# A change to a kernel

A Trainium2 kernel in raw Bass. Each change is traced through the code before it is run; then its result is given, and at the end why.

## The inputs

From the reference program:

~~~python
D_MODEL = 1024
BATCH = 1
SEQ = 512
DEPTH = 1
CTX_LEN = 256
GRID_W = 64
ROPE_BASE = 10000.0
NORM_EPS = 1e-6
DA_HEADS = 4
DA_QK_DIM = 64
DA_V_DIM = 2 * DA_QK_DIM
DA_WIDTH = DA_HEADS * DA_V_DIM
Q_BLOCK = 128
GLA_HEADS = 4
GLA_K_DIM = 64
GLA_V_DIM = 128
GLA_WIDTH = GLA_HEADS * GLA_V_DIM
GLA_GATE_RANK = 16
GLA_GATE_TAU = 16.0
GLA_CHUNK = 64
MIX_WIDTH = DA_WIDTH + GLA_WIDTH
IN_PROJ_SIZES = (DA_HEADS * 2 * DA_QK_DIM, DA_HEADS * 2 * DA_QK_DIM, DA_WIDTH,
                 GLA_HEADS * GLA_K_DIM, GLA_HEADS * GLA_K_DIM, GLA_WIDTH, GLA_WIDTH,
                 GLA_GATE_RANK, GLA_GATE_RANK)
IN_PROJ_DIM = sum(IN_PROJ_SIZES)
N_GROUPS = 4
EXPERTS_PER_GROUP = 8
N_EXPERTS = N_GROUPS * EXPERTS_PER_GROUP
TOP_K = 2
EXPERT_HIDDEN = 512
DISPATCH_BLOCK = 128
DEPTH_2 = 2
D_FF = 2816
FFN_RES_SCALE = 0.5
A_HEADS = 8
A_HEAD_DIM = 64
A_PATTERNS = ((128, 1), (512, 4), (2048, 16))
A_BLOCK = 128
B_HEADS = 4
B_HEAD_DIM = 128
B_CONV = 4
B_CHUNK = 64
C_GROUPS = 4
def setup_inputs(seed=0):
    out = dict(first_inputs(seed))
    for name, value in second_inputs(seed + 1).items():
        if name != "x":
            out[name + "_2"] = value
    return out
def setup_inputs(seed=0):
    import zlib
    import numpy as np
    out = dict(_drawn_inputs(seed))
    spreads = {}
    factors = {'norm_mix_g': 3.892,
     'da_lambda': 6.947,
     'da_subln_g': 36.155,
     'gla_gate_b': 3.247,
     'gla_norm_g': 8.0,
     'router_group_b': 44.168,
     'router_expert_b': 29.824,
     'odd_conv_b_2': 3.826,
     'odd_d_skip_2': 9.578,
     'norm_ffn_g': 8.0}
    for name, (base, spread) in spreads.items():
        noise = np.random.default_rng([zlib.crc32(name.encode()), seed]).standard_normal(out[name].shape)
        drawn = base * np.exp(spread * noise) if base else spread * noise
        out[name] = jnp.asarray(drawn.astype(out[name].dtype))
    for name, factor in factors.items():
        out[name] = (out[name] * factor).astype(out[name].dtype)
    return out
~~~

## The kernel

This version passes the check below. Parts that the changes do not touch are left out, as marked.

~~~python
from contextlib import ExitStack
import numpy as np
import concourse.bass as bass
from concourse import mybir
from concourse.alu_op_type import AluOpType as ALU
F32 = mybir.dt.float32
F32R = mybir.dt.float32r
I32 = mybir.dt.int32
U32 = mybir.dt.uint32
ACT = mybir.ActivationFunctionType
AX = mybir.AxisListType
P = 128
BANK = 512
EPS = 1e-6
D = 1024
KD = D // P
SEQ = 512
CTX = 256
NT = SEQ // P
NC = CTX // P
ALL = NT + NC
CHUNK = 64
NEG = -1e30
class Stage(ExitStack):
# ... lines 25 to 32 stand in the diff
        return sem
    def block(self):
        return self.enter_context(self.nc.Block())
    def __exit__(self, *error):
        done = super().__exit__(*error)
        low = high = None
        for n in sorted(self.sems) + [None]:
            if n is not None and high is not None and n == high + 1:
                high = n
                continue
            if low is not None:
                self.nc.gpsimd.sem_clear(range(low, high + 1))
            low = high = n
# ... lines 46 to 53 left out
def constants():
# ... lines 55 to 78 left out
    tok = np.arange(SEQ)
# ... lines 80 to 85 left out
    at, cols, data = {}, 0, []
    for name, a in parts.items():
        a = np.ascontiguousarray(a, dtype=np.float32)
        at[name] = (cols, a.shape[1])
# ... lines 90 to 92 left out
CONST_DATA, CONST_AT = constants()
class Core:
    def __init__(self, nc, args, es):
        self.nc, self.a = nc, args
        self.table = es.enter_context(nc.sbuf_tensor("const_table", [P, CONST_DATA.shape[1]], F32))
        self.x = es.enter_context(nc.sbuf_tensor("x_tokens", [P, NT, D], F32))
        self.gains = es.enter_context(nc.sbuf_tensor("norm_gain_cols", [P, 2 * 6 * KD], F32))
        self.rs = es.enter_context(nc.sbuf_tensor("x_inverse_rms", [P, NT], F32))
        self.ps = es.enter_context(nc.psum_tensor("psum_banks", [P, 8, BANK], F32))
        self.expert_rows = self.scratch("expert_rows", [N_BLOCKS * P, D])
        self.scattered = es.enter_context(nc.semaphore("rows_scattered"))
        self.experts_in = es.enter_context(nc.semaphore("first_experts_in"))
        self.gathered = es.enter_context(nc.semaphore("rows_gathered"))
    def c(self, name):
        at, n = CONST_AT[name]
        return self.table[:, at:at + n]
    def norm_gain(self, layer, n):
        at = (layer * 6 + n) * KD
        return self.gains[:, at:at + KD]
    def scratch(self, name, shape, dt=F32):
        return self.nc.dram_tensor(name, shape, dt, kind="Internal").ap()
def load_all(k, name, loads):
    with Stage(k.nc, name) as s:
        loaded = s.sem("loaded")
        block = s.block()
        @block.sync
        def _(sp):
# ... lines 120 to 179 stand in the diff
    with Stage(nc, name) as s:
        junk = s.sb("junk", [P, 2, width])
        ss = s.sb("ss", [P, n]) if sums is None else sums
        rs = s.sb("rs", [P, n])
        squares, root, chain = s.sem("squares"), s.sem("root"), s.sem("chain")
        block = s.block()
        @block.scalar
        def _(eng):
            for g, (src, _) in enumerate(groups if sums is None else []):
                if g > 1:
                    eng.wait_ge(squares, g - 1)
                nc.scalar.activation(junk[:, g % 2, :], src, ACT.Square, accum_out=ss[:, g:g + 1]).then_inc(squares, 1)
            eng.wait_ge(chain, 1)
            nc.scalar.activation(rs[:], ss[:], ACT.Sqrt).then_inc(root, 1)
            eng.wait_ge(chain, 2)
            for g in range(1, n, 2):
                nc.scalar.activation(groups[g][1], groups[g][0], ACT.Copy, scale=rs[:, g:g + 1])
        @block.vector
        def _(v):
            link = in_order(v, chain)
            if sums is None:
                v.wait_ge(squares, n)
            link(nc.vector.tensor_scalar(ss[:], ss[:], 1.0 / width, eps, ALU.mult, ALU.add))
            v.wait_ge(root, 1)
            link(nc.vector.reciprocal(rs[:], rs[:]))
            for g in range(0, n, 2):
                nc.vector.tensor_scalar(groups[g][1], groups[g][0], rs[:, g:g + 1], None, ALU.mult)
class Split:
    def __init__(self, high, low):
# ... lines 209 to 216 stand in the diff
    return nc.tensor.matmul(out, lhs.low, rhs.high, start=False, stop=stop, skip_group_check=True)
def load_ahead(sp, loads, loaded):
    for dst, src in loads:
        sp.dma_start(dst, src).then_inc(loaded, 16)
    if loads:
        sp.wait_ge(loaded, 16 * len(loads))
def turn(k, name, jobs, tiles, ahead=()):
    nc = k.nc
    cols = tiles * P
    split = isinstance(jobs[0][1], Split)
    with Stage(nc, name) as s:
        turned, out_v, out_s = s.sem("turned"), s.sem("out_v"), s.sem("out_s")
        whole_ok = s.sem("whole_ok")
        whole = s.sb("whole", [P, 2, cols]) if split and jobs[0][3] is not None else None
        ahead_in = s.sem("ahead_in")
        block = s.block()
        @block.sync
        def _(sp):
            load_ahead(sp, ahead, ahead_in)
        @block.tensor
        def _(pe):
            for i, (sources, _, _, _) in enumerate(jobs):
# ... lines 239 to 245 left out
                    last = nc.tensor.transpose(k.ps[:, i % 8, t * P:(t + 1) * P], src, k.c("ident"))
                last.then_inc(turned, 1)
        @block.vector
        def _(v):
            for i in range(0, len(jobs), 1 if split else 2):
                _, dst, gain, shift = jobs[i]
                bank = k.ps[:, i % 8, 0:cols]
                if split:
                    v.wait_ge(out_s, i + 1)
                    high = dst.high.bitcast(F32)
                    if shift is not None:
                        nc.vector.tensor_scalar(whole[:, i % 2, :], bank, gain, shift, ALU.mult, ALU.add).then_inc(whole_ok, 1)
                        v.wait_ge(whole_ok, i + 1)
                        nc.vector.tensor_tensor(dst.low, whole[:, i % 2, :], high, ALU.subtract).then_inc(out_v, 1)
                    elif gain is not None:
                        nc.vector.scalar_tensor_tensor(out=dst.low, in0=bank, scalar=gain, in1=high, op0=ALU.mult,
                                                       op1=ALU.subtract).then_inc(out_v, 1)
                    else:
                        nc.vector.tensor_tensor(dst.low, bank, high, ALU.subtract).then_inc(out_v, 1)
                    continue
                v.wait_ge(turned, i + 1)
# ... lines 267 to 270 left out
                else:
                    nc.vector.tensor_scalar(dst, bank, gain, shift, ALU.mult, ALU.add).then_inc(out_v, 1)
        @block.scalar
        def _(eng):
            for i in range(0 if split else 1, len(jobs), 1 if split else 2):
                _, dst, gain, shift = jobs[i]
                eng.wait_ge(turned, i + 1)
                nc.scalar.activation(dst.high if split else dst, k.ps[:, i % 8, 0:cols], ACT.Identity,
                                     bias=0.0 if shift is None else shift,
                                     scale=1.0 if gain is None else gain).then_inc(out_s, 1)
CHUNK_COLS = 256
class Conv:
    def __init__(self, taps, bias, at, tiles):
        self.taps, self.bias, self.at, self.tiles = taps, bias, at, tiles
    def tap(self, n, tile):
        return self.taps[:, bass.ds(tile + (n * self.tiles + self.at), 1)]
    def shift(self, tile):
        return 0.0 if self.bias is None else self.bias[:, bass.ds(tile + self.at, 1)]
def first_chunk(raw, w_dram, first=0):
    return [(raw[:], w_dram.rearrange("(k p) n -> p k n", p=P)[:, :, first:first + CHUNK_COLS])]
def project(k, name, x, w_dram, parts, raw=None, k_tiles=KD):
    nc = k.nc
    wv = w_dram.rearrange("(k p) n -> p k n", p=P)
    chunks = sum(part[1] for part in parts) // CHUNK_COLS
    convolved = any(len(part) > 4 for part in parts)
    with Stage(nc, name) as s:
# ... lines 297 to 300 left out
        w_in, high_ok, low_ok, mm = s.sem("w_in"), s.sem("high_ok"), s.sem("low_ok"), s.sem("mm")
        free_v, free_s = s.sem("bank_free_v"), s.sem("bank_free_s")
        if convolved:
            late = s.sb("late", [P, 2, SEQ + 3])
            acc = s.sb("acc", [P, 2, SEQ])
            cleared, tapped, silu_ok = s.sem("cleared"), s.sem("tapped"), s.sem("silu_ok")
        block = s.block()
# ... lines 308 to 435 left out
def by_tokens(dst, at=0):
# ... lines 437 to 447 left out
        high_ok, low_ok = s.sem("high_ok"), s.sem("low_ok")
        block = s.block()
        @block.scalar
        def _(eng):
            nc.scalar.activation(dst.high, src, ACT.Copy).then_inc(high_ok, 1)
        @block.vector
        def _(v):
            v.wait_ge(high_ok, 1)
            nc.vector.tensor_tensor(dst.low, src, dst.high.bitcast(F32), ALU.subtract).then_inc(low_ok, 1)
DA_H, DA_QK, DA_V = 4, 64, 128
GLA_H, GLA_K, GLA_V, RANK = 4, 64, 128, 16
GLA_QK = GLA_H * GLA_K
TAU = 16.0
KEYS = SEQ + CTX
# ... lines 462 to 464 left out
    table = k.c("rope").rearrange("p (t n) -> p t n", t=NT)
# ... lines 466 to 481 left out
    first = 3 * 512 + 2 * GLA_QK + 2 * 512
# ... lines 483 to 486 left out
        low = s.sb("low", [2 * RANK + 1, KEYS])
        na = s.sb("na", [P, ALL, 2 * GLA_QK])
        w_in_sem, cleared, mm, low_ok = s.sem("w_in"), s.sem("cleared"), s.sem("mm"), s.sem("low_ok")
        exped, w_high, w_low = s.sem("exped"), s.sem("w_high"), s.sem("w_low")
        zmm, zc, nab, lg, gd = s.sem("z_mm"), s.sem("z_copied"), s.sem("neg_abs"), s.sem("log"), s.sem("g_done")
        tiles = list(enumerate(rotated))
        turns = [(s.sb(f"rope_a{n}", [P, 2, 512]), s.sb(f"rope_b{n}", [P, 2, 512]),
                  s.sem(f"rope_products{n}"), s.sem(f"rope_ok{n}")) for n in range(2)]
        block = s.block()
        @block.gpsimd
        def _(pool):
            rope(k, pool, nc.gpsimd, tiles[0:2], *turns[0])
# ... lines 499 to 554 left out
        mm, bc, dd, ee, out = s.sem("mm"), s.sem("b_copied"), s.sem("diff_ok"), s.sem("exps"), s.sem("out")
        block = s.block()
# ... lines 557 to 593 left out
        mm, chain = s.sem("mm"), s.sem("chain")
        cleared = s.sem("cleared")
        block = s.block()
# ... lines 597 to 627 left out
    orders = [scan_order(d) for d in range(2)]
# ... lines 629 to 631 left out
        block = s.block()
# ... lines 633 to 677 left out
        def _(eng):
            for t in range(NT):
                eng.wait_ge(used, 2 * t + 2)
                first = 4 + 2 * (t % 2)
                nc.scalar.activation(out(t).rearrange("p (h b n) -> p b h n", b=2, h=2),
                                     k.ps[:, first:first + 2, 0:2 * P].rearrange("p b (h n) -> p b h n", h=2),
                                     ACT.Copy).then_inc(copied, 1)
def diff_attention(k, q_t, k_t, vals, lam_rows, lambda_init, out, zeroed):
    nc = k.nc
    scale = DA_QK ** -0.5
# ... lines 688 to 690 left out
    with Stage(nc, "diff_attn") as s:
# ... lines 692 to 701 left out
        comb, turned, a_in, pv, outc = s.sem("combined"), s.sem("turned"), s.sem("a_t_in"), s.sem("pv"), s.sem("out")
        block = s.block()
        @block.gpsimd
        def _(pool):
            nc.gpsimd.memset(zeros[:], 0.0).then_inc(zeros_ok, 1)
        @block.sync
        def _(sp):
            groups = zeroed.rearrange("(g t p) d -> g p t d", p=P, t=3)
            sp.wait_ge(zeros_ok, 1)
            for n in range(groups.shape[0]):
                sp.dma_start(groups[n], zeros[:]).then_inc(zeros_out, 16)
            sp.wait_ge(zeros_out, 16 * groups.shape[0])
# ... lines 714 to 744 left out
                        last = nc.tensor.transpose(k.ps[:, 4 + b, col * P:(col + 1) * P], a[:, u % 2, q * P:(q + 1) * P], k.c("ident"))
# ... lines 746 to 749 left out
        def _(eng):
            eng.wait_ge(lam_ok, 2)
            nc.scalar.activation(lam[:, 2:4], lam[:, 0:2], ACT.Exp).then_inc(lam_exp, 1)
            for u in range(U + 1):
                if u < U:
                    for m in range(2):
# ... lines 756 to 759 left out
                        nc.scalar.activation(p[:, u % 2, m, :], banks(m), ACT.Exp, bias=mx[:, n:n + 1], scale=scale,
                                             accum_out=den[:, n:n + 1]).then_inc(soft, 1)
                if u:
# ... lines 763 to 766 left out
                    nc.scalar.activation(at_[:, w % 2, :], k.ps[:, 4:6, :].rearrange("p b n -> p (b n)")[:, 0:KEYS],
                                         ACT.Copy).then_inc(a_in, 1)
        @block.vector
        def _(v):
# ... lines 771 to 778 left out
            def maxima(u):
                for m in range(2):
# ... lines 781 to 783 left out
                    nc.vector.tensor_scalar(mx[:, n:n + 1], mx[:, n:n + 1], -scale, None, ALU.mult).then_inc(biased, 1)
# ... lines 785 to 789 left out
            for u in range(U):
# ... lines 791 to 795 left out
                if u >= 2:
                    v.wait_ge(turned, u - 1)
# ... lines 798 to 803 left out
def norm_heads(k, name, x, groups, width, mult=None, eps=EPS):
    nc = k.nc
    with Stage(nc, name) as s:
        sq = s.sb("sq", [P, groups, width])
        ss, rs = s.sb("ss", [P, groups]), s.sb("rs", [P, groups])
        squared, chain, root = s.sem("squared"), s.sem("chain"), s.sem("root")
        block = s.block()
        @block.scalar
        def _(eng):
            nc.scalar.activation(sq[:], x, ACT.Square).then_inc(squared, 1)
            eng.wait_ge(chain, 2)
            nc.scalar.activation(rs[:], ss[:], ACT.Sqrt).then_inc(root, 1)
        @block.vector
        def _(v):
# ... lines 818 to 821 left out
            v.wait_ge(root, 1)
# ... lines 823 to 826 left out
def silu_rows(k, name, parts):
    nc = k.nc
    with Stage(nc, name) as s:
        done = s.sem("done")
        block = s.block()
        @block.scalar
        def _(eng):
            for x in parts:
                nc.scalar.activation(x, x, ACT.Silu).then_inc(done, 1)
# ... lines 836 to 839 left out
        block = s.block()
        @block.vector
        def _(v):
            link = in_order(v, chain)
            factor = gain.unsqueeze(1).to_broadcast([P, NT, D])
            link(nc.vector.tensor_tensor(y, y, factor, ALU.mult))
            link(nc.vector.tensor_tensor(k.x[:], k.x[:], y, ALU.add))
def first_mixer(k, es, mod_rows):
    nc, a = k.nc, k.a
    w_in = a["w_in"][0]
    q_dec = [[None] * 2 for _ in range(2)]
# ... lines 851 to 877 stand in the diff
            (3 * 512, 2 * GLA_QK, feature_units([(0, 512), (512, 256)]), by_features(qk_t))])
        gates(k, h_t, w_in, a["gla_gate_w2"][0], a["gla_gate_b"][0], g, [tok[:, NC + t, 0:1024] for t in range(NT)])
    y = sb(outer, "mix", [P, NT, D])
    da_v = tok[:, :, 2 * 512:3 * 512]
    gla_v = tok[:, :, 3 * 512:4 * 512]
    with ExitStack() as st:
        q_t, k_t = sb(st, "q_t", [P, DA_H, SEQ]), sb(st, "k_t", [P, DA_H, KEYS])
        lam_rows = sb(st, "lam_rows", [P, 4, DA_QK])
        load_all(k, "lam_in", [(lam_rows[:], a["da_lambda"].to_broadcast([P, 4, DA_QK]))])
        turn(k, "turn_qk", [([tok[:, NC + t, i * P:(i + 1) * P] for t in range(NT)],
                             q_t[:, i, :] if i < 4 else k_t[:, i - 4, CTX:KEYS], None, None) for i in range(8)], NT)
        turn(k, "turn_kc", [([tok[:, t, (4 + i) * P:(5 + i) * P] for t in range(NC)],
                             k_t[:, i, 0:CTX], None, None) for i in range(4)], NC)
        diff_attention(k, q_t, k_t, da_v, lam_rows, 0.8 - 0.6, lambda t: y[:, t, 0:512],
                       k.expert_rows)
    with ExitStack() as st:
# ... lines 894 to 929 left out
def scale_gain(k, name, pairs):
# ... lines 931 to 933 left out
        block = s.block()
        @block.vector
        def _(v):
            for scale, gain in pairs:
                nc.vector.scalar_tensor_tensor(out=scale, in0=scale, scalar=1.0, in1=gain, op0=ALU.add,
                                               op1=ALU.mult).then_inc(done, 1)
# ... lines 940 to 943 left out
        block = s.block()
        @block.vector
        def _(v):
            nc.vector.tensor_scalar(x, x, factor, None, ALU.mult).then_inc(done, 1)
GROUPS, PER_GROUP = 4, 8
N_E = GROUPS * PER_GROUP
# ... lines 950 to 954 left out
def narrow_projection(k, name, h, w_rows, bias, n, out):
    nc = k.nc
    with Stage(nc, name) as s:
# ... lines 958 to 960 left out
        mm, lt_ok, turned = s.sem("mm"), s.sem("biased"), s.sem("turned")
        block = s.block()
# ... lines 963 to 970 left out
                last = nc.tensor.transpose(k.ps[:, 1, t * n:(t + 1) * n], lt[:, t * P:(t + 1) * P], k.c("ident")[0:n, 0:n])
            last.then_inc(turned, 1)
        @block.scalar
        def _(eng):
            nc.scalar.activation(w.high[:], w_rows[:], ACT.Copy).then_inc(w_high, 1)
        @block.vector
        def _(v):
            v.wait_ge(w_high, 1)
            nc.vector.tensor_tensor(w.low[:], w_rows[:], w.high[:].bitcast(F32), ALU.subtract).then_inc(w_low, 1)
            v.wait_ge(mm, 1)
            nc.vector.tensor_scalar(lt[:], k.ps[0:n, 0, :], bias, None, ALU.add).then_inc(lt_ok, 1)
            v.wait_ge(turned, 1)
            nc.vector.tensor_copy(out, k.ps[:, 1, 0:NT * n].rearrange("p (t n) -> p t n", t=NT))
def route(k, logits, weights, dest, block_e):
    nc = k.nc
    with Stage(nc, "route") as s:
# ... lines 987 to 995 left out
        both, pos = small("both", NT, N_E), small("pos", NT, N_E)
# ... lines 997 to 1001 left out
        first = s.sb("first", [P, N_E])
# ... lines 1003 to 1006 left out
        chain, exps, mm = s.sem("chain"), s.sem("exps"), s.sem("mm")
        ready, both_ok = s.sem("ready"), s.sem("both_ok")
        block = s.block()
        @block.scalar
        def _(eng):
            eng.wait_ge(ready, 1)
            nc.scalar.activation(ge[:], ge[:], ACT.Exp).then_inc(exps, 1)
            eng.wait_ge(ready, 2)
            nc.scalar.activation(top[1][:], top[1][:], ACT.Exp).then_inc(exps, 1)
        @block.tensor
        def _(pe):
            pe.wait_ge(both_ok, 1)
            rhs = both[:].rearrange("p t e -> p (t e)")
            nc.tensor.matmul(k.ps[:, 0, 0:NT * N_E], k.c("before"), rhs, start=True, stop=True)
            nc.tensor.matmul(k.ps[:, 1, 0:NT * N_E], k.c("ones"), rhs, start=True, stop=True).then_inc(mm, 1)
# ... lines 1022 to 1094 left out
        block = s.block()
        @block.gpsimd
        def _(pool):
            for t in range(NT):
                for i in range(TOP):
                    n = t * TOP + i
                    pool.indirect_dma_start(out=table, out_offset=bass.IndirectOffsetOnAxis(ap=dest[:, n:n + 1], axis=0),
                                            in_=rows[:, t, :], in_offset=None).then_inc(out, 16)
            pool.wait_ge(out, 16 * NT * TOP)
# ... lines 1104 to 1107 left out
        block = s.block()
        @block.gpsimd
        def _(pool):
            for n in range(NT * TOP):
                pool.indirect_dma_start(out=rows[:, n, :], out_offset=None, in_=table,
                                        in_offset=bass.IndirectOffsetOnAxis(ap=dest[:, n:n + 1], axis=0)).then_inc(loaded, 16)
            pool.wait_ge(loaded, 16 * NT * TOP)
# ... lines 1115 to 1118 left out
        block = s.block()
        @block.sync
        def _(sp):
            for e in range(2):
                for slot, w, rows in zip(slots, weights, (KD, KD, HT)):
                    sp.dma_start(slot[:, e], expert_weights(w, e, rows)).then_inc(k.experts_in, 16)
# ... lines 1125 to 1139 left out
        gu_in, d_in, x_in, y_out = ([s.sem(f"{n}{j}") for j in range(2)] for n in ("gate_up_in", "down_in", "x_in", "y_out"))
        x_turned, xt_ok, gate_mm, up_mm, silu_ok, h_ok = (s.sem(n) for n in ("x_turned", "xt_ok", "gate_mm", "up_mm", "silu_ok", "h_ok"))
        h_turned, ht_ok, down_mm, y_ok = (s.sem(n) for n in ("h_turned", "ht_ok", "down_mm", "y_ok"))
        block = s.block()
# ... lines 1144 to 1176 left out
                    last = nc.tensor.transpose(k.ps[:, q // 4, (q % 4) * P:(q % 4 + 1) * P], x[:, j, q::KD], k.c("ident"))
# ... lines 1178 to 1189 left out
                    last = nc.tensor.transpose(k.ps[:, 4, c * P:(c + 1) * P], hh[:, c::HT], k.c("ident"))
# ... lines 1191 to 1272 left out
        junk = s.sb("junk", [P, 2, D])
        rs = s.sb("rs", [P, NT])
        row0, both, scaled, added = s.sem("row0"), s.sem("both"), s.sem("gated"), s.sem("added")
        squares, mean, root, inverse, x_ok = (s.sem(n) for n in ("squares", "mean", "root", "inverse", "x_ok"))
        block = s.block()
# ... lines 1278 to 1324 left out
def rows_affine(k, name, x, gain, shift=None):
# ... lines 1326 to 1328 left out
        block = s.block()
        @block.vector
        def _(v):
            link = in_order(v, chain)
            link(nc.vector.tensor_tensor(x, x, gain.unsqueeze(1).to_broadcast([P, NT, D]), ALU.mult))
            if shift is not None:
                link(nc.vector.tensor_tensor(x, x, shift.unsqueeze(1).to_broadcast([P, NT, D]), ALU.add))
# ... lines 1336 to 1339 left out
    table = k.expert_rows
    def sb(stack, name, shape, dt=F32):
        return stack.enter_context(nc.sbuf_tensor(name, shape, dt))
    outer = es.enter_context(ExitStack())
# ... lines 1344 to 1351 left out
        h_t = split_sb(st, nc, "h2_t", [P, KD, SEQ])
        rows = sb(st, "mod_rows2", [P, 3, D])
# ... lines 1354 to 1377 left out
        rows = sb(st, "expert_rows_sb", [P, NT * TOP, D])
# ... lines 1379 to 1392 left out
        buf = s.sb("rows", [P, P])
        loaded, turned, done = s.sem("loaded"), s.sem("turned"), s.sem("done")
        block = s.block()
        @block.sync
        def _(sp):
            at = 0
            for src, dst in rows:
                sp.dma_start(buf[at:at + dst.shape[1], :], src).then_inc(loaded, 16)
                at += dst.shape[1]
        @block.tensor
        def _(pe):
            pe.wait_ge(loaded, 16 * len(rows))
            nc.tensor.transpose(k.ps[:, 0, 0:total], buf[0:total, :], k.c("ident")[0:total, 0:total]).then_inc(turned, 1)
        @block.vector
        def _(v):
            v.wait_ge(turned, 1)
            at = 0
            for _, dst in rows:
                nc.vector.tensor_copy(dst, k.ps[:, 0, at:at + dst.shape[1]]).then_inc(done, 1)
                at += dst.shape[1]
# ... lines 1413 to 1424 left out
        whole = s.sb("whole", [P, 2, SEQ])
        w_in = [s.sem(f"w_in{j}") for j in range(2)]
        w_high, w_low, gate_mm, up_mm = s.sem("w_high"), s.sem("w_low"), s.sem("gate_mm"), s.sem("up_mm")
        silu_ok, whole_ok, h_high, h_low = s.sem("silu_ok"), s.sem("whole_ok"), s.sem("h_high"), s.sem("h_low")
        down_mm, done = s.sem("down_mm"), s.sem("done")
        block = s.block()
# ... lines 1431 to 1555 left out
        xn = s.sb("xn", [P, NT, D])
        scaled_v, scaled_s, turned = s.sem("scaled_v"), s.sem("scaled_s"), s.sem("turned")
        high_ok, low_ok = s.sem("high_ok"), s.sem("low_ok")
        ahead_in = s.sem("ahead_in")
        block = s.block()
        @block.sync
        def _(sp):
            load_ahead(sp, ahead, ahead_in)
        @block.tensor
        def _(pe):
            for t in range(NT):
                pe.wait_ge(scaled_s if t % 2 else scaled_v, t // 2 + 1)
                for i in range(KD):
                    last = nc.tensor.transpose(k.ps[:, i, t * P:(t + 1) * P], xn[:, t, i * P:(i + 1) * P], k.c("ident"))
                    if t == NT - 1:
                        last.then_inc(turned, 1)
        @block.scalar
        def _(eng):
            for t in range(1, NT, 2):
                nc.scalar.activation(xn[:, t, :], k.x[:, t, :], ACT.Copy, scale=k.rs[:, t:t + 1]).then_inc(scaled_s, 1)
            for i in range(KD):
                eng.wait_ge(turned, i + 1)
                nc.scalar.activation(u.high[:, i, :], k.ps[:, i, :], ACT.Copy, scale=gain[:, i:i + 1]).then_inc(high_ok, 1)
# ... lines 1579 to 1590 left out
        junk, part = s.sb("junk", [P, 2, D]), s.sb("part", [P, 2, D])
        rs = s.sb("rs", [P, NT])
        gain_in, turned, squares, mean, root = (s.sem(n) for n in ("gain_in", "turned", "squares", "mean", "root"))
        inverse, product_ok, x_ok, x_mean, x_root = (s.sem(n) for n in ("inverse", "product", "x_ok", "x_mean", "x_root"))
        block = s.block()
        @block.sync
        def _(sp):
            sp.dma_start(gain[:], everywhere(gain_row)).then_inc(gain_in, 16)
# ... lines 1599 to 1651 left out
def ffn(k, name, layer, which):
    nc, a = k.nc, k.a
    nw = a["norm_w_2"][layer]
    first = 4 * which
    w_gate, w_up, w_down = (a[w][layer, which] for w in ("ffn_w_gate_2", "ffn_w_up_2", "ffn_w_down_2"))
    with ExitStack() as st:
        raw = st.enter_context(nc.sbuf_tensor(f"{name}_raw", [P, 2, 2 * KD * P], F32))
# ... lines 1659 to 1672 left out
        block = s.block()
        @block.vector
        def _(v):
            nc.vector.scalar_tensor_tensor(out=na[:], in0=x, scalar=-1.0, in1=x, op0=ALU.mult, op1=ALU.min).then_inc(negated, 1)
            v.wait_ge(logged, 1)
            nc.vector.scalar_tensor_tensor(out=out, in0=x, scalar=0.0, in1=na[:], op0=ALU.max, op1=ALU.add).then_inc(done, 1)
        @block.scalar
        def _(eng):
            eng.wait_ge(negated, 1)
            nc.scalar.activation(na[:], na[:], ACT.Exp).then_inc(exped, 1)
            eng.wait_ge(exped, 1)
            nc.scalar.activation(na[:], na[:], ACT.Ln, bias=1.0).then_inc(logged, 1)
WIN_H, WIN_D = 8, 64
# ... lines 1686 to 1688 left out
    scale = WIN_D ** -0.5
# ... lines 1690 to 1696 left out
        inverse, scaled, turned, pt_in = s.sem("inverse"), s.sem("scaled"), s.sem("turned"), s.sem("pt_in")
        pv, copied = s.sem("pv"), s.sem("copied")
        score_banks = (0, 1, 6)
        block = s.block()
# ... lines 1701 to 1728 left out
                    last = nc.tensor.transpose(k.ps[:, 2 + u % 2, q * P:(q + 1) * P], p[:, u % 2, q * P:(q + 1) * P], k.c("ident"))
# ... lines 1730 to 1785 left out
def unit_columns(k, x_t, scales, eps=EPS):
# ... lines 1787 to 1790 left out
        squared, summed, chain, root = s.sem("squared"), s.sem("summed"), s.sem("chain"), s.sem("root")
        block = s.block()
        @block.tensor
        def _(pe):
            for i in range(n):
                pe.wait_ge(squared, i + 1)
                if i >= 2:
                    pe.wait_ge(chain, 3 * (i - 2) + 1)
                nc.tensor.matmul(k.ps[:, i % 2, :], k.c("ones"), sq[:, i % 2, :], start=True, stop=True).then_inc(summed, 1)
# ... lines 1800 to 1823 left out
        mm, chain, done = s.sem("mm"), s.sem("chain"), s.sem("done")
        sub = s.sem("sub")
        block = s.block()
# ... lines 1827 to 1835 left out
        def _(v):
            link = in_order(v, chain)
            v.wait_ge(mm, 1)
            link(nc.vector.tensor_copy(cum, k.ps[:, 0, 0:n]))
            link(nc.vector.tensor_copy(last, k.ps[:, 1, 0:n]))
            nc.vector.tensor_tensor(rest, last, cum, ALU.subtract).then_inc(sub, 1)
        @block.scalar
        def _(eng):
            eng.wait_ge(chain, 1)
            nc.scalar.activation(exps, cum, ACT.Exp).then_inc(done, 1)
            nc.scalar.activation(ends, k.ps[:, 2:4, 0:n], ACT.Exp).then_inc(done, 1)
            eng.wait_ge(sub, 1)
            nc.scalar.activation(rest, rest, ACT.Exp).then_inc(done, 1)
def delta_pairs(k, q_t, k_t, g, beta, cum, a_t, qk_t, q_dec):
    nc = k.nc
    H, W = DELTA_H, DELTA_H * P
    with Stage(nc, "delta_pairs") as s:
        dec, strict, eg = s.sb("decay", [P, 2, W]), s.sb("strict", [P, 2, W]), s.sb("exp_cum", [P, 2, W])
        mm, shifted, dec_ok, done = s.sem("mm"), s.sem("shifted"), s.sem("decay_ok"), s.sem("done")
        chain = s.sem("chain")
        block = s.block()
# ... lines 1857 to 1866 left out
                    nc.tensor.matmul(k.ps[:, b + 1, at], beta[:, t, h:h + 1].to_broadcast([P, P]), k.c("ident"), start=True, stop=True)
# ... lines 1868 to 1871 left out
        def _(eng):
            for t in range(NT):
                eng.wait_ge(shifted, t + 1)
                nc.scalar.activation(eg[:, t % 2, :], k.ps[:, 4 * (t % 2), :], ACT.Exp).then_inc(dec_ok, 1)
                nc.scalar.activation(dec[:, t % 2, :], dec[:, t % 2, :], ACT.Exp).then_inc(dec_ok, 1)
# ... lines 1877 to 1895 left out
def delta_inverse(k, a_t, x, z):
    nc = k.nc
    W = DELTA_H * P
# ... lines 1899 to 1929 left out
        def _(eng):
            for u in range(len(units)):
                eng.wait_ge(mm1, u + 1)
                if u >= 2:
                    eng.wait_ge(mm2, u - 1)
                nc.scalar.activation(prod[:, u % 2, :], k.ps[:, 4 * (u % 2), :], ACT.Copy).then_inc(prod_ok, 1)
# ... lines 1936 to 1975 left out
        def _(v):
            for t in range(NT):
                v.wait_ge(mm, t + 1)
                nc.vector.tensor_copy(u[:, t, :], k.ps[:, t, :]).then_inc(u_ok, 1)
        @block.scalar
        def _(eng):
            for t in range(NT):
                eng.wait_ge(mm, t + 1)
                nc.scalar.activation(w_t[:, :, t * P:(t + 1) * P], k.ps[:, 4 + t, :].rearrange("p (h n) -> p h n", h=DELTA_H),
                                     ACT.Copy).then_inc(w_ok, 1)
def delta_scan(k, u, w_t, q_dec, qk_t, k_dec, ends, out):
    nc = k.nc
    H, W = DELTA_H, DELTA_H * P
# ... lines 1989 to 2040 left out
        def _(eng):
            for c in range(chunks):
                t, half = divmod(c, 2)
                rows = slice(half * CHUNK, (half + 1) * CHUNK)
                eng.wait_ge(o_mm, c + 1)
                nc.scalar.activation(out[rows, t, :], k.ps[rows, 2 + c % 2, :], ACT.Copy).then_inc(o_ok, 1)
# ... lines 2047 to 2051 left out
        def _(v):
            link = in_order(v, chain)
            for step in steps:
                link(step(k.nc.vector))
# ... lines 2056 to 2060 left out
        def _(eng):
            k.nc.scalar.activation(x, x, func).then_inc(done, 1)
# ... lines 2063 to 2068 left out
        def sb(stack, name, shape):
            return stack.enter_context(nc.sbuf_tensor(f"even_{name}", shape, F32))
# ... lines 2071 to 2147 left out
def ssd_scan(k, xdt, b_tok, bc_t, acc, cum, exps, rest, ends, xs, skip, z, squares):
    nc = k.nc
    R, W = SSD_R, SSD_R * SSD_P
    units = [(t, g) for t in range(NT) for g in range(SSD_G)]
    U = len(units)
    with Stage(nc, "ssd") as s:
# ... lines 2154 to 2240 left out
        def _(eng):
            def square(n):
# ... lines 2243 to 2246 left out
                nc.scalar.activation(junk[:, n % 2, :], xdt[:, t, g * W:(g + 1) * W], ACT.Square,
                                     accum_out=squares[:, n:n + 1]).then_inc(squared, 1)
# ... lines 2249 to 2295 left out
def odd_layer(k):
    nc, a = k.nc, k.a
    w_in = a["odd_w_in_2"][0]
    nw = a["norm_w_2"][1]
    with ExitStack() as st:
        def sb(stack, name, shape):
            return stack.enter_context(nc.sbuf_tensor(f"odd_{name}", shape, F32))
# ... lines 2303 to 2305 left out
        with ExitStack() as s1:
            z = sb(s1, "z", [P, NT, SSD_IN])
            cols = sb(s1, "cols", [P, 24 * 4 + 24])
# ... lines 2309 to 2311 left out
            with ExitStack() as s2:
# ... lines 2313 to 2318 left out
                whole = feature_units([(0, SEQ)])
# ... lines 2320 to 2353 left out
        norm_rows(k, "odd_groups", [(v, v) for v in groups], 512, sums=group_ss)
        y_t = split_sb(st, nc, "odd_y_t", [P, 16, SEQ])
# ... lines 2356 to 2358 left out
        turn(k, "odd_turn_y", [([y[:, t, i * P:(i + 1) * P] for t in range(NT)], y_t[:, i, :], gains[:, i:i + 1], None)
# ... lines 2360 to 2364 left out
    column_tables(k, "norm_gains", [(k.a["norm_w_2"].rearrange("l r (k p) -> (l r k) p", p=P), k.gains[:])])
    ffn(k, "f0", 0, 0)
    even_layer(k)
    ffn(k, "f1", 0, 1)
    ffn(k, "f2", 1, 0)
    odd_layer(k)
    ffn(k, "f3", 1, 1)
def build_program(nc, args, out):
# ... lines 2373 to 2381 stand in the diff
        with Stage(nc, "finish") as s:
            stored = s.sem("stored")
            block = s.block()
            @block.sync
            def _(sp):
                sp.dma_start(out[0].rearrange("(t p) d -> p t d", p=P), k.x[:]).then_inc(stored, 16)
                sp.wait_ge(stored, 16)
def kernel(**inputs):
# ... lines 2390 to 2392 left out
    arrays, args = {}, {}
    for name, value in dict(inputs, const_table=CONST_DATA).items():
        a = np.ascontiguousarray(value)
        arrays[f"in_{name}"] = a
        args[name] = nc.dram_tensor(f"in_{name}", a.shape, mybir.dt.from_np(a.dtype), kind="ExternalInput").ap()
    out = nc.dram_tensor("out_0", (1, SEQ, D), F32, kind="ExternalOutput").ap()
    build_program(nc, args, out)
    r = _run(nc, [arrays], core_ids=[0])
    return r.results[0]["out_0"]
~~~

## The check

Each version is built for the chip and then run in the instruction-level simulator with its race detector on. The run must end, and the outputs must be finite and agree with the reference within bounds. A version can fail by a data race, a semaphore race, a deadlock, NaN or inf, wrong values, a read of memory that it has not written, or a refusal by the build. The simulator fills memory that was never written with NaN and refuses most reads of bytes that still belong to an earlier tile. The race detector takes semaphore waits and drains, with what follows from them, as order. Queue order serves between TensorE's matmuls and transposes, except in the row-tile case below; on another engine it does not order a compute instruction's write after an earlier compute instruction's read, whatever the distance. It also counts as data races, when nothing orders them, two engines on one PSUM bank and 32-partition quadrant, reads included; two matmuls from different row tiles of one tiling mode into one bank and quadrant; and two Pool instructions in which different Q7 cores both read or both write the same 16 partitions, the cores being counted from each operand's start partition. A wait on an engine's compute instruction covers its earlier compute instructions. Most reads of SBUF or PSUM bytes last written under another tensor's name are refused, padding included.

## Change 1, to the kernel above

~~~diff
--- before.py
+++ after.py
@@ -25,8 +25,8 @@
     def __init__(self, nc, name):
         super().__init__()
         self.nc, self.name, self.sems = nc, name, []
-    def sb(self, name, shape, dt=F32):
-        return self.enter_context(self.nc.sbuf_tensor(f"{self.name}_{name}", shape, dt))
+    def sb(self, name, shape, dt=F32, side=None):
+        return self.enter_context(self.nc.sbuf_tensor(f"{self.name}_{name}", shape, dt, side=side))
     def sem(self, name):
         sem = self.enter_context(self.nc.semaphore(f"{self.name}_{name}"))
         self.sems.append(sem.num)
@@ -120,60 +120,147 @@
             for dst, src in loads:
                 sp.dma_start(dst, src, allow_slow_non_contiguous=True).then_inc(loaded, 16)
             sp.wait_ge(loaded, 16 * len(loads))
-def columns(row, n=KD):
-    return row.rearrange("(k p) -> p k", p=P)
-def modulation(k, mod_rows):
+MOD_COLS = 2 * D
+MOD_BLOCKS = MOD_COLS // BANK
+MOD_GROUPS = 6 * D // MOD_COLS
+MOD_RING = 8
+STRIP = 32
+def entry(k, mod_rows, h):
     nc, a = k.nc, k.a
-    n_chunks = 6 * D // BANK
-    with Stage(nc, "mod") as s:
-        cond = s.sb("cond", [P, KD, 2])
-        act = s.sb("act", [P, KD, 2])
-        bias = s.sb("bias", [2, 6 * D])
-        row = s.sb("row", [2, 6 * D])
-        w = s.sb("w", [P, 3, KD, BANK])
-        cond_in, w_in = s.sem("cond_in"), [s.sem(f"w_in{j}") for j in range(3)]
-        act_ok, mm, bank_free, out = s.sem("act"), s.sem("mm"), s.sem("bank_free"), s.sem("out")
-        block = s.block()
-        wv = a["w_ada"][0].rearrange("(k p) n -> p k n", p=P)
+    with Stage(nc, "entry") as s:
+        cond, act = s.sb("cond", [P, 2, KD]), s.sb("act", [P, 2, KD])
+        bias = s.sb("bias", [P, MOD_GROUPS, BANK])
+        first, rest = s.sb("first", [P, BANK]), s.sb("rest", [P, MOD_GROUPS - 1, BANK])
+        cols = s.sb("cols", [P, MOD_BLOCKS, P])
+        scales = s.sb("scales", [P, 2, 4, 2])
+        w = s.sb("w", [P, MOD_RING, MOD_COLS])
+        ctx, xn = s.sb("ctx", [P, NC, D]), s.sb("xn", [P, ALL, D])
+        junk, whole = s.sb("junk", [P, 2, D]), s.sb("whole", [P, 2, SEQ])
+        ss, rs = s.sb("ss", [P, ALL]), s.sb("rs", [P, ALL])
+        cond_in, small_in, x_in, table_in = s.sem("cond_in"), s.sem("small_in"), s.sem("x_in"), s.sem("table_in")
+        w_in = [s.sem(f"w_in{n}") for n in range(MOD_RING)]
+        act_ok, mm, cleared, rows_ok, cols_mm, cols_ok = (s.sem(n) for n in ("act", "mm", "cleared", "rows_ok", "cols_mm", "cols_ok"))
+        scales_ok, rest_ok, rest_out = s.sem("scales_ok"), s.sem("rest_ok"), s.sem("rest_out")
+        squares, mean, root, inverse, xn_v, xn_s = (s.sem(n) for n in ("squares", "mean", "root", "inverse", "xn_v", "xn_s"))
+        turned, high_ok, whole_ok, low_ok = (s.sem(n) for n in ("turned", "high_ok", "whole_ok", "low_ok"))
+        block = s.block()
+        wv = a["w_ada"][0].rearrange("(p k) n -> p k n", k=KD)
+        rows = [ctx[:, t, :] for t in range(NC)] + [k.x[:, t, :] for t in range(NT)]
+        jobs = [(1, i, 0, NC) for i in range(KD)] + [(0, i, NC, NT) for i in range(KD)]
+        TURN_BANKS = 4
+        def strip(j, n=1):
+            return slice(j * STRIP, j * STRIP + n)
+        def shift(r, i):
+            at = (i // 4) * STRIP + r
+            return cols[:, i % 4, at:at + 1]
+        def scale(r, i):
+            return scales[:, r, i % 4, i // 4:i // 4 + 1]
         @block.sync
         def _(sp):
-            sp.dma_start(cond[:, :, 0], columns(a["c"][0]), allow_slow_non_contiguous=True).then_inc(cond_in, 16)
-            sp.dma_start(cond[:, :, 1], columns(a["c_ctx"]), allow_slow_non_contiguous=True).then_inc(cond_in, 16)
-            for r in range(2):
-                sp.dma_start(bias[r:r + 1, :], a["b_ada"]).then_inc(cond_in, 16)
-            for n in range(3):
-                sp.dma_start(w[:, n], wv[:, :, n * BANK:(n + 1) * BANK]).then_inc(w_in[n], 16)
-            with sp.Fori(1, n_chunks // 3) as i:
-                for j in range(3):
-                    sp.wait_ge(mm, i * 3 + (j - 2))
-                    sp.dma_start(w[:, j], wv[:, :, bass.ds((i * 3 + j) * BANK, BANK)]).then_inc(w_in[j], 16)
-            sp.wait_ge(bank_free, 2 + n_chunks)
-            sp.dma_start(mod_rows, row[:]).then_inc(out, 16)
-            sp.wait_ge(out, 16)
-        @block.scalar
-        def _(eng):
-            eng.wait_ge(cond_in, 64)
-            nc.scalar.activation(act[:], cond[:], ACT.Silu).then_inc(act_ok, 1)
+            for r, row in enumerate((a["c"][0], a["c_ctx"])):
+                sp.dma_start(cond[:, r, :], row.rearrange("(p k) -> p k", k=KD)).then_inc(cond_in, 16)
+            sp.dma_start(ctx[:], a["ctx"][0].rearrange("(t p) d -> p t d", p=P)).then_inc(x_in, 16)
+            sp.dma_start(k.x[:], a["x"][0].rearrange("(t p) d -> p t d", p=P)).then_inc(x_in, 16)
+            for n in range(MOD_GROUPS * KD):
+                g, q = divmod(n, KD)
+                if n >= MOD_RING:
+                    sp.wait_ge(mm, n - MOD_RING + 1)
+                sp.dma_start(w[:, n % MOD_RING, :], wv[:, q, g * MOD_COLS:(g + 1) * MOD_COLS]).then_inc(w_in[n % MOD_RING], 16)
+            sp.wait_ge(rest_ok, (MOD_GROUPS - 1) * MOD_BLOCKS)
+            to = mod_rows[0:1, MOD_COLS:].rearrange("o (g j n) -> j o g n", j=MOD_BLOCKS, n=BANK)
+            for j in range(MOD_BLOCKS):
+                sp.dma_start(to[j], rest[strip(j), :, :]).then_inc(rest_out, 16)
+            sp.wait_ge(rest_out, 16 * MOD_BLOCKS)
         @block.tensor
         def _(pe):
+            def piece(n):
+                g, q = divmod(n, KD)
+                pe.wait_ge(w_in[n % MOD_RING], (n // MOD_RING + 1) * 16)
+                for j in range(MOD_BLOCKS):
+                    last = nc.tensor.matmul(k.ps[strip(j, 2), g, :], act[:, :, q], w[:, n % MOD_RING, j * BANK:(j + 1) * BANK],
+                                            start=q == 0, stop=q == KD - 1)
+                last.then_inc(mm, 1)
             pe.wait_ge(act_ok, 1)
-            with pe.Fori(0, n_chunks // 3) as i:
-                for j in range(3):
-                    pe.wait_ge(w_in[j], (i + 1) * 16)
-                    pe.wait_ge(bank_free, i * 3 + j + 1)
-                    b = k.ps[0:2, j, :]
-                    for t in range(KD):
-                        last = nc.tensor.matmul(b, act[:, t, :], w[:, j, t, :], start=t == 0, stop=t == KD - 1)
-                    last.then_inc(mm, 1)
-        @block.vector
-        def _(v):
-            v.wait_ge(cond_in, 64)
-            v.sem_inc(bank_free, 2)
-            with v.Fori(0, n_chunks // 3) as i:
-                for j in range(3):
-                    v.wait_ge(mm, i * 3 + j + 1)
-                    cols = bass.ds((i * 3 + j) * BANK, BANK)
-                    nc.vector.tensor_tensor(row[:, cols], k.ps[0:2, j, :], bias[:, cols], ALU.add).then_inc(bank_free, 1)
+            for q in range(KD):
+                piece(q)
+            pe.wait_ge(rows_ok, MOD_BLOCKS)
+            pe.wait_ge(small_in, 16 * (2 * MOD_BLOCKS + 2))
+            pe.wait_ge(table_in, 16)
+            for c in range(4):
+                last = nc.tensor.transpose(k.ps[:, 3, c * P:(c + 1) * P], first[:, c * P:(c + 1) * P], k.c("ident"))
+            last.then_inc(cols_mm, 1)
+            pe.wait_ge(xn_v, ALL // 2)
+            pe.wait_ge(xn_s, ALL // 2)
+            for n, (r, i, at, tiles) in enumerate(jobs):
+                if n >= TURN_BANKS:
+                    pe.wait_ge(low_ok, n - TURN_BANKS + 1)
+                for t in range(tiles):
+                    last = nc.tensor.transpose(k.ps[:, 4 + n % TURN_BANKS, t * P:(t + 1) * P], xn[:, at + t, i * P:(i + 1) * P], k.c("ident"))
+                last.then_inc(turned, 1)
+                piece(KD + n)
+        @block.scalar
+        def _(eng):
+            eng.dma_start(k.table[:], a["const_table"]).then_inc(table_in, 16)
+            eng.wait_ge(cleared, 1)
+            for j in range(2):
+                eng.dma_start(first[j * STRIP + 2:j * STRIP + 3, :], a["norm_mix_g"][:, j * BANK:(j + 1) * BANK]).then_inc(small_in, 16)
+            from_bias = a["b_ada"].rearrange("o (g j n) -> j o g n", j=MOD_BLOCKS, n=BANK)
+            for j in range(MOD_BLOCKS):
+                for r in range(2):
+                    eng.dma_start(bias[j * STRIP + r:j * STRIP + r + 1, :, :], from_bias[j]).then_inc(small_in, 16)
+            eng.wait_ge(cond_in, 32)
+            nc.scalar.activation(act[:], cond[:], ACT.Silu).then_inc(act_ok, 1)
+            eng.wait_ge(x_in, 32)
+            for t in range(ALL):
+                if t > 1:
+                    eng.wait_ge(squares, t - 1)
+                nc.scalar.activation(junk[:, t % 2, :], rows[t], ACT.Square, accum_out=ss[:, t:t + 1]).then_inc(squares, 1)
+            eng.wait_ge(mean, 1)
+            nc.scalar.activation(rs[:], ss[:], ACT.Sqrt).then_inc(root, 1)
+            eng.wait_ge(inverse, 1)
+            for t in range(1, ALL, 2):
+                nc.scalar.activation(xn[:, t, :], rows[t], ACT.Copy, scale=rs[:, t:t + 1]).then_inc(xn_s, 1)
+            eng.wait_ge(scales_ok, 2)
+            for n, (r, i, at, tiles) in enumerate(jobs):
+                eng.wait_ge(turned, n + 1)
+                to = h.high[:, i, at * P:(at + tiles) * P]
+                nc.scalar.activation(to, k.ps[:, 4 + n % TURN_BANKS, 0:tiles * P], ACT.Identity, bias=shift(r, i),
+                                     scale=scale(r, i)).then_inc(high_ok, 1)
+        @block.vector
+        def _(v):
+            nc.vector.memset(first[:], 0.0).then_inc(cleared, 1)
+            v.wait_ge(squares, ALL)
+            nc.vector.tensor_scalar(ss[:], ss[:], 1.0 / D, EPS, ALU.mult, ALU.add).then_inc(mean, 1)
+            v.wait_ge(root, 1)
+            nc.vector.reciprocal(rs[:], rs[:]).then_inc(inverse, 1)
+            v.wait_ge(inverse, 1)
+            for t in range(0, ALL, 2):
+                nc.vector.tensor_scalar(xn[:, t, :], rows[t], rs[:, t:t + 1], None, ALU.mult).then_inc(xn_v, 1)
+            v.wait_ge(small_in, 16 * (2 * MOD_BLOCKS + 2))
+            v.wait_ge(mm, KD)
+            for j in range(MOD_BLOCKS):
+                nc.vector.tensor_tensor(first[strip(j, 2), :], k.ps[strip(j, 2), 0, :], bias[strip(j, 2), 0, :], ALU.add).then_inc(rows_ok, 1)
+            v.wait_ge(cols_mm, 1)
+            nc.vector.tensor_copy(cols[:].rearrange("p c n -> p (c n)"), k.ps[:, 3, :]).then_inc(cols_ok, 1)
+            v.wait_ge(cols_ok, 1)
+            strips = cols[:].rearrange("p c (j r) -> p c j r", r=STRIP)
+            for r in range(2):
+                nc.vector.scalar_tensor_tensor(out=scales[:, r], in0=strips[:, :, 2:4, r], scalar=1.0, in1=strips[:, :, 0:2, 2],
+                                               op0=ALU.add, op1=ALU.mult).then_inc(scales_ok, 1)
+            v.wait_ge(scales_ok, 2)
+            for n, (r, i, at, tiles) in enumerate(jobs):
+                v.wait_ge(turned, n + 1)
+                part = whole[:, n % 2, 0:tiles * P]
+                span = slice(at * P, (at + tiles) * P)
+                nc.vector.tensor_scalar(part, k.ps[:, 4 + n % TURN_BANKS, 0:tiles * P], scale(r, i), shift(r, i),
+                                        ALU.mult, ALU.add).then_inc(whole_ok, 1)
+                v.wait_ge(whole_ok, n + 1)
+                v.wait_ge(high_ok, n + 1)
+                nc.vector.tensor_tensor(h.low[:, i, span], part, h.high[:, i, span].bitcast(F32), ALU.subtract).then_inc(low_ok, 1)
+            for g in range(1, MOD_GROUPS):
+                v.wait_ge(mm, (g + 1) * KD)
+                for j in range(MOD_BLOCKS):
+                    nc.vector.tensor_tensor(rest[strip(j), g - 1, :], k.ps[strip(j), g, :], bias[strip(j), g, :], ALU.add).then_inc(rest_ok, 1)
 def norm_rows(k, name, groups, width, eps=EPS, sums=None):
     nc = k.nc
     n = len(groups)
@@ -209,8 +296,8 @@
         self.high, self.low = high, low
     def __getitem__(self, at):
         return Split(self.high[at], self.low[at])
-def split_sb(stack, nc, name, shape):
-    return Split(*(stack.enter_context(nc.sbuf_tensor(f"{name}_{part}", shape, F32R)) for part in ("high", "low")))
+def split_sb(stack, nc, name, shape, side=None):
+    return Split(*(stack.enter_context(nc.sbuf_tensor(f"{name}_{part}", shape, F32R, side=side)) for part in ("high", "low")))
 def product(nc, out, lhs, rhs, start, stop):
     nc.tensor.matmul(out, lhs.high, rhs.high, start=start, stop=False, skip_group_check=True)
     nc.tensor.matmul(out, lhs.high, rhs.low, start=False, stop=False, skip_group_check=True)
@@ -851,27 +938,12 @@
     outer = es.enter_context(ExitStack())
     def sb(stack, name, shape):
         return stack.enter_context(nc.sbuf_tensor(name, shape, F32))
-    tok = sb(outer, "tok", [P, ALL, 5 * 512])
-    qk_t = sb(outer, "gla_qk_t", [P, 4, KEYS])
-    g = sb(outer, "log_gates", [P, ALL, 2 * GLA_QK])
     with ExitStack() as st:
-        h_t = split_sb(st, nc, "h_t", [P, KD, KEYS])
-        cond = sb(st, "cond_cols", [P, 5, KD])
-        with ExitStack() as st2:
-            ctx = sb(st2, "ctx_rows", [P, NC, D])
-            xn = sb(st2, "xn_all", [P, ALL, D])
-            load_all(k, "ctx_in", [
-                (ctx[:], a["ctx"][0].rearrange("(t p) d -> p t d", p=P)),
-                (cond[:, 0, :], columns(a["norm_mix_g"][0])),
-                (cond[:, 1, :], columns(mod_rows[0, 0:D])), (cond[:, 2, :], columns(mod_rows[0, D:2 * D])),
-                (cond[:, 3, :], columns(mod_rows[1, 0:D])), (cond[:, 4, :], columns(mod_rows[1, D:2 * D]))])
-            scale_gain(k, "cond", [(cond[:, 2, :], cond[:, 0, :]), (cond[:, 4, :], cond[:, 0, :])])
-            norm_rows(k, "norm_mix", [(ctx[:, t, :], xn[:, t, :]) for t in range(NC)]
-                      + [(k.x[:, t, :], xn[:, NC + t, :]) for t in range(NT)], D)
-            turn(k, "turn_ctx", [([xn[:, t, i * P:(i + 1) * P] for t in range(NC)], h_t[:, i, 0:CTX],
-                                  cond[:, 4, i:i + 1], cond[:, 3, i:i + 1]) for i in range(KD)], NC)
-            turn(k, "turn_lat", [([xn[:, NC + t, i * P:(i + 1) * P] for t in range(NT)], h_t[:, i, CTX:KEYS],
-                                  cond[:, 2, i:i + 1], cond[:, 1, i:i + 1]) for i in range(KD)], NT)
+        h_t = split_sb(st, nc, "h_t", [P, KD, KEYS], side="right")
+        entry(k, mod_rows, h_t)
+        tok = sb(outer, "tok", [P, ALL, 5 * 512])
+        qk_t = sb(outer, "gla_qk_t", [P, 4, KEYS])
+        g = sb(outer, "log_gates", [P, ALL, 2 * GLA_QK])
         project(k, "mix_in", h_t, w_in, [
             (0, 3 * 512, token_units(ALL), by_tokens(tok)),
             (3 * 512 + 2 * GLA_QK, 2 * 512, token_units(ALL), by_tokens(tok, 3 * 512)),
@@ -2373,9 +2445,6 @@
     with ExitStack() as es:
         k = Core(nc, args, es)
         mod_rows = k.scratch("mod_rows", [2, 6 * D])
-        load_all(k, "start", [(k.table[:], args["const_table"]),
-                              (k.x[:], args["x"][0].rearrange("(t p) d -> p t d", p=P))])
-        modulation(k, mod_rows)
         first_mixer(k, es, mod_rows)
         first_experts(k, es, mod_rows)
         second_block(k)
~~~

### Trace

1. Hunks in order.
   - `Stage.sb` and `split_sb` gain a `side` argument.
   - `columns`/`modulation` go. `entry` fuses modulation, norm and turns, using PSUM banks 0-2 (rows), 3 (columns) and 4-7 (turns), an 8-slot ring `w`, and semaphores `mm`, `turned`, `high_ok`, `whole_ok`, `low_ok` and others.
   - `first_mixer` puts `h_t` on the right, calls `entry`, then allocates `tok`, `qk_t`, `g`. Its load, scale, norm and two turns go.
   - `build_program` drops the `start` load and `modulation`.

2. Space in `entry`, bytes per partition. `w` 8*2048*4 = 65536, `xn` 24576, `ctx` 8192, `junk` 8192, `bias` 6144, `rest` 4096, `whole` 4096, `first` 2048, `cols` 2048, and small tiles of 240 give 125168. `h_t` adds 2*8*768*4 = 49152; `x` and gains add about 16784. The sum is 191104 plus the constant table, whose width is left out, so the total cannot be formed. How the builder treats `side` is not visible either.

3. Weight ring. MOD_BLOCKS = 4, MOD_GROUPS = 3, so n runs 0..23. Load 8 waits `mm` >= 1, load 23 waits `mm` >= 16. `piece(8)` waits `w_in[0]` >= 32, and `piece(23)` waits `w_in[7]` >= 48. Each slot's next DMA is issued only after the matmul that consumed its previous one, so no two DMAs in flight share a semaphore. This closes on `sp.wait_ge(mm, n - MOD_RING + 1)`.

4. Could the four strips clear each other's accumulation? `k.ps[strip(j, 2), g, :]` starts at partitions 0, 32, 64, 96, one quadrant each. The Trainium skill's PSUM page gives a zero region as one bank times the quadrants written, so `start=q == 0` in strip 1 leaves strip 0's bits alone. Groups 1 and 2 use other banks than the interleaved transposes. The group check itself is not printed.

5. Contraction mapping. `cond` uses `"(p k) -> p k"` and `wv` uses `"(p k) n -> p k n"`, both with k=KD: row p*8+q on both sides. `act[:, :, q]` is a [128, 2] stationary operand with the rows c and c_ctx. The products agree.

6. Small loads. `small_in` gets 2 gain DMAs and 8 bias DMAs: 160, equal to `16 * (2 * MOD_BLOCKS + 2)`. Is `first` fully written before its transpose? The memset covers all 128 partitions, the gain DMAs to partitions 2 and 34 follow `cleared`, and the adds precede `rows_ok` 4. PE waits on both and on `table_in` 16 for the identity. No unwritten bytes are read.

7. Column indices. Transposing block c gives `cols[:, c, p] = first[p, c*128 + lane]`. For i = 5, `shift(1, 5)` takes c = 1, column 33: feature 512+128+lane = 5*128+lane, row c_ctx. Right. `scales[:, r]` is (strip 2..3 + 1) * gain row 2 of strips 0..1, shaped [4, 2], and `scale` reads [i % 4, i // 4]. Jobs use r=1 for context, r=0 for tokens. Values match the removed code.

8. Norm chain. Square t reuses `junk` slot t%2 after `squares` >= t-1. `mean`, `root`, `inverse` order the in-place updates, and both engines wait `inverse` before scaling. PE waits `xn_v` 3 and `xn_s` 3; with ALL = 6 each engine issues 3. Closed.

9. Turn loop, PE side. Job 0 writes bank 4, job 3 bank 7, job 4 bank 4 again after `low_ok` >= 1. `low` for job 0 follows both `whole_ok` 1 and `high_ok` 1, so both readers have left before rewriting. Job 15 waits `low_ok` 12. No cycle: Vector's `rest` adds come after its 16 jobs and need `mm` 16 and 24, which PE reaches without them.

10. Turn loop, the two readers. Do ScalarE and VectorE read one bank without order? ScalarE at job 0: `eng.wait_ge(turned, n + 1)`, then an activation on `k.ps[:, 4 + n % TURN_BANKS, 0:tiles * P]` into `h.high`. VectorE at job 0: `v.wait_ge(turned, n + 1)`, then `nc.vector.tensor_scalar(part, k.ps[:, 4 + n % TURN_BANKS, 0:tiles * P], ...)`. Both waits are met by the same increment of `turned`. The wait that would order them, `v.wait_ge(high_ok, n + 1)`, stands after the `tensor_scalar`, and ScalarE never waits on `whole_ok`.

11. Is there an indirect order? ScalarE also waits `scales_ok` 2 before job 0; VectorE waits the same value. That orders both after the scale instructions but not against each other. At a middle job, n = 7, both read bank 7 after `turned` 8, again unordered. At n = 15 the same holds. The two accesses cover all 128 partitions, hence every quadrant of one bank. The old split `turn` had `v.wait_ge(out_s, i + 1)` before any Vector read of the bank; the new code moved the read ahead of the corresponding wait. The PSUM page states that ScalarE-read with VectorE-read on one bank and quadrant raises a collision, and the check counts such reads as a data race. The suspicion stands.

12. Remaining places. Vector's `rows_ok` adds read bank 0 after `mm` 8 while PE waits `rows_ok`; bank 3 is read after `cols_mm` while PE moves to bank 4. `rest` reads bank 1 after `mm` 16 and bank 2 after `mm` 24. Only row 0, columns 2048 on, of `mod_rows` is stored; later readers are partly left out. `k.x` and the table are loaded in `entry` and waited for through `x_in` and `table_in`.

13. Weighing. The bank conflict in the turn loop recurs in all 16 jobs and has no ordering wait, so a detector that uses waits as order would report it on every schedule. An unseen space or builder refusal is the lesser possibility. The forecast is a PSUM bank race between ScalarE's `high` activation and VectorE's `whole` product, at the first turn job.

Verdict before the run: it fails with a data race (chance of passing: 4 in 100).

### Result

The version failed with a data race.

~~~text
PsumBankConflict: PSUM bank conflict (core 0): DVE READ(psum_banks) and the earlier Activation READ(psum_banks) both use PSUM bank 4, partitions 0-31, and nothing orders them: the earlier instruction is Activation instruction #23 and engine DVE is only synchronized with Activation instructions through #22.
Prior Instruction I-329 : ACT Activation wait:S[entry_turned]>=1 out=[dt.float32r@h_t_high_set:[[6144, 128], [1, 256]]] in=[dt.float32@psum_banks_set+2048:[[4096, 128], [1, 256]], dt.float32@entry_cols_set+1:[[512, 128], [1, 1]], dt.float32@entry_scales_set+8:[[16, 128], [1, 1]], 0] func=ActivationFunctionType.Identity  update:S[entry_high_ok]++1
Current Instruction I-384 : DVE TensorScalarPtr wait:S[entry_turned]>=1 out=[dt.float32@entry_whole_set:[[1024, 128], [1, 256]]] in=[dt.float32@psum_banks_set+2048:[[4096, 128], [1, 256]], dt.float32@entry_scales_set+8:[[16, 128], [1, 1]], dt.float32@entry_cols_set+1:[[512, 128], [1, 1]]] op0=AluOpType.mult reverse0=False op1=AluOpType.add reverse1=False apply_transpose=False is_tensor_scalar_addr=False is_scalar_tensor_tensor=False is_tensor_tensor_scan=False negate_second_output=False  update:S[entry_whole_ok]++1
~~~

## Trying a fix

Steps 10 and 11 found this. Activation #23 is job 0's `high` read of bank 4 and I-384 is VectorE's `whole` read, both released by `entry_turned` 1. VectorE's wait on `high_ok` has to move ahead of that read, in every job.

~~~diff
--- before.py
+++ after.py
@@ -251,4 +251,5 @@
             for n, (r, i, at, tiles) in enumerate(jobs):
                 v.wait_ge(turned, n + 1)
+                v.wait_ge(high_ok, n + 1)
                 part = whole[:, n % 2, 0:tiles * P]
                 span = slice(at * P, (at + tiles) * P)
@@ -256,5 +257,4 @@
                                         ALU.mult, ALU.add).then_inc(whole_ok, 1)
                 v.wait_ge(whole_ok, n + 1)
-                v.wait_ge(high_ok, n + 1)
                 nc.vector.tensor_tensor(h.low[:, i, span], part, h.high[:, i, span].bitcast(F32), ALU.subtract).then_inc(low_ok, 1)
             for g in range(1, MOD_GROUPS):
~~~

In all 16 jobs the VectorE read now follows the ScalarE read, and PE rewrites a bank only after `low_ok`. ScalarE waits on nothing from VectorE inside the loop except through the bank ring, so no cycle appears. Counts and space are unchanged, and reuse of `whole` stays covered by the intervening `whole_ok` wait. The remaining risk is a later fault in lines not printed, such as a reader of `mod_rows` outside the stored range; a pass is likely. Chance of passing: 89 in 100.

The patched version passed the check.

The run confirms the moved wait in all 16 jobs in the simulator; the patched version was not run on a chip. The patch cures the fault: VectorE's read of the bank now follows ScalarE's. It gives up the overlap of these two reads within a job and nothing else of the change. The `turned` wait that it keeps is implied by `high_ok`. The printed code shows no other place to mend.

## Why change 1 failed

The deciding rule, in the stated check and the Trainium skill's PSUM page, is that two engines on one bank and 32-partition quadrant need an order, reads included. Before the change, the split `turn` waited on `out_s` ahead of VectorE's read.

A chip would be exposed too: the PSUM page measured ScalarE-read with VectorE-read raising `PSUM_COLLISION`, with mostly wrong data, when the accesses overlap. One semaphore releases both here, so overlap is likely; not run.

The trace in hindsight. The forecast was right, down to the first turn job. Steps 10 and 11 decided it, and both hold. Step 2 left the space total open because the table width is not printed, and step 4 left the group check open; the patched version was built and passed with both unchanged, so those doubts close for this check. Step 12's later readers of `mod_rows` rest partly on left-out lines; the patched version keeps that store as well.

To carry over. When a rewritten evacuation lets ScalarE and VectorE both read one PSUM bank and 32-partition quadrant, check that a wait, direct or through other engines, puts one engine's read after the other's completion, and not merely its later use of the result; a shared wait on the producer gives the two reads no order.
